# A change to a kernel

A Trainium2 kernel in raw Bass. Each change is traced through the code before it is run; then its result is given, and at the end why.

## The inputs

From the reference program:

~~~python
D_MODEL = 1024
BATCH = 1
SEQ = 256
DEPTH = 1
CTX_LEN = 256
GRID_W = 64
D_FOURIER = D_MODEL // 2
FOURIER_GROUPS = 4
FOURIER_GROUP_DIM = D_FOURIER // FOURIER_GROUPS
D_REC = D_MODEL - D_FOURIER
REC_HEADS = 4
REC_HEAD_DIM = D_REC // REC_HEADS
CHUNK = 64
SUB_CHUNK = 16
N_EXPERTS = 16
EC_CAPACITY_FACTOR = 2
D_EXPERT = 2816
NORM_EPS = 1e-6
D_IN = D_FOURIER + 5 * D_REC
N_ADA = 6
HEAD_DIM = 64
N_ATTN_HEADS = (D_MODEL // 2) // HEAD_DIM
ATTN_WIDTH = N_ATTN_HEADS * HEAD_DIM
MOBA_BLOCK = 256
MOBA_TOPK = 3
Q_CHUNK = 128
SGU_WIDTH = D_MODEL // 2
N_SGU_GROUPS = 8
SGU_GROUP_DIM = SGU_WIDTH // N_SGU_GROUPS
SGU_CHUNK = 128
D_FF = 4 * D_MODEL
N_MOD = 6
IN_WIDTH = 3 * ATTN_WIDTH + 2 * SGU_WIDTH + 2 * D_MODEL
EPS = 1e-6
_first_inputs = second_inputs
_narrow_inputs = second_inputs
DEPTH_3 = 2
N_ATT_HEADS = 8
ATT_WIDTH = N_ATT_HEADS * HEAD_DIM
N_CONV_GROUPS = 8
CONV_WIDTH = 512
MIX_WIDTH = ATT_WIDTH + CONV_WIDTH
IN_COLS = 4 * ATT_WIDTH + 4 * CONV_WIDTH
def setup_inputs(seed=0):
    out = dict(first_inputs(seed))
    for name, value in second_inputs(seed + 1).items():
        if name != "x":
            out[name + "_2"] = value
    for name, value in third_inputs(seed + 2).items():
        if name != "x":
            out[name + "_3"] = value
    return out
def setup_inputs(seed=0):
    import zlib
    import numpy as np
    out = dict(_drawn_inputs(seed))
    spreads = {}
    factors = {'ctx': 2.885,
     'c_ctx': 3.389,
     'g_mix': 4.074,
     'lb_logits': 3.625,
     'g_rec': 7.449,
     'g_ffn': 3.747,
     'b_ada_3': 8.0,
     'pre_norm_g_3': 7.95,
     'rel_bias_3': 8.0,
     'post_norm_g_3': 8.0}
    for name, (base, spread) in spreads.items():
        noise = np.random.default_rng([zlib.crc32(name.encode()), seed]).standard_normal(out[name].shape)
        drawn = base * np.exp(spread * noise) if base else spread * noise
        out[name] = jnp.asarray(drawn.astype(out[name].dtype))
    for name, factor in factors.items():
        out[name] = (out[name] * factor).astype(out[name].dtype)
    return out
~~~

## The kernel

This version passes the check below. Parts that the changes do not touch are left out, as marked.

~~~python
from contextlib import ExitStack
import numpy as np
import concourse.bass as bass
from concourse import mybir
F32 = mybir.dt.float32
F32R = mybir.dt.float32r
I32 = mybir.dt.int32
ALU = mybir.AluOpType
ACT = mybir.ActivationFunctionType
AX_X = mybir.AxisListType.X
P = 128
T = 256
NT = T // P
D = 1024
KD = D // P
EPS = 1e-6
HEADS = 4
# ... lines 18 to 20 left out
CG = 4
FJ = F_EXP // CG
FC = F_EXP // P
ATT = 8
# ... lines 25 to 52 left out
def constants():
    out = np.zeros((P, NCONST), np.float32)
    def put(name, a):
        at, k = CCOL[name]
# ... lines 57 to 60 left out
    put("ones", np.ones((P, P)))
# ... lines 62 to 69 left out
    put("slots", np.broadcast_to(np.arange(1, SLOTS + 1), (P, SLOTS)))
# ... lines 71 to 82 left out
    count = sum(((n <= w // 2) & (n % d == 0)).astype(int) for w, d in ((128, 1), (512, 4), (2048, 16)))
    offsets = np.zeros((33, 512), np.float32)
    offsets[bucket, np.arange(off.size)] = 1.0
    offsets[32, :off.size] = np.where(count > 0, np.log(np.maximum(count, 1)), NEG)
# ... lines 87 to 105 stand in the diff
UCOL = T + 2
class Plan:
    def __init__(self):
        self.n = 0
# ... lines 110 to 112 left out
        self.before = {}
# ... lines 114 to 141 left out
    def split(self, u, col, w, done=None):
        self.splits.append(dict(u=u, col=col, w=w, done=done))
        return len(self.splits) - 1
    def dense(self, cols, kinds, turned=(), after=lambda i: None, flips=(), spare=(), order=None, pieces_of=None):
        pieces = []
        n = 0
        while n < cols // P:
            inside = any(a <= n < b for a, b in turned)
            end = min([cols // P] + [a for a, _ in turned if a > n])
            k = 2 if inside else min(WCOL // P, end - n)
            pieces.append((n, k, inside))
            n += k
        units = []
        for n, k, inside in [pieces[i] for i in order or range(len(pieces))]:
            first = pieces_of if not units else None
            u = self.unit(0 if first else 1)
            todo = [(n, which) for which in kinds(n)] if inside else \
                [e for i in range(n, n + k)
                 for e in [(i, which) for which in kinds(i)] + [(name, t) for m, name in flips if m == i for t in range(NT)]]
            parts = [self.split(u, i * P, k * P) for i in range(k)]
            for i, s in enumerate(parts if first else ()):
                self.splits[s]["landed"] = f"{first}{i}"
            assert not inside or parts[0] % 2 == 0
            items = [self.block(u, i == len(todo) - 1, flip=m, t=which) if isinstance(m, str) else
                     self.block(u, i == len(todo) - 1, n=m, turned=inside, src=which, col=(m - n) * P, s=parts[m - n])
                     for i, (m, which) in enumerate(todo)]
            assert "flip" not in items[-1]
            for it in items:
                it["bank"] = it["b"] % 4
                it["free"] = it["b"] - 3
            if len(units) == 1:
                for it, bank in zip(items[1:], spare):
                    it["bank"] = bank
                    it["free"] = 0
            for it in [it for it in items if "s" in it]:
                for j in range(2 if inside else 1):
                    self.splits[it["s"] + j]["done"] = it["done"]
            units.append(dict(u=u, c0=n * P, w=k * P, items=items))
            after(len(units) - 1)
        return units
# ... lines 182 to 187 left out
                   if "flip" not in it and it["n"] <= n < it["n"] + (2 if it["turned"] else 1))
def flipped_by(units, name):
    return 1 + max(it["b"] for g in units for it in g["items"] if it.get("flip") == name)
def build(nc, inp, scratch, out):
# ... lines 192 to 198 stand in the diff
    out1 = plan.dense(D, lambda n: ["cat"])
    o0, o1, o2 = [plan.where[g["u"]] for g in out1]
    ada[4] += [plan.unit(at=s) for s in (spare, o0, o1, o2, spare, o0, o1)]
    exp_cycle = (11, 7, 9, 8, 10, 6, 4, o2, spare, o0, o1, 5)
    exp0, pe0 = plan.n, plan.counts["unit_used"]
    for i in range(EXPERTS * EXP_UNITS):
        plan.unit(at=exp_cycle[i % SLOTS_ALL])
    assert EXP_UNITS % SLOTS_ALL == 0
    in2 = plan.dense(4608, lambda n: ["lat"], flips=[(FLIP_AT, "v"), (21, "vs")], spare=(6, 7), pieces_of="in2_first")
    proj2 = []
    for c0 in range(0, D, WCOL):
# ... lines 210 to 212 left out
        proj2.append(dict(u=u, c0=c0, w=w, items=[
            plan.block(u, n == ns[-1] and s == 1, n=n, col=n * P - c0, src=s) for s in (0, 1) for n in ns]))
    out2 = plan.dense(D, lambda n: ["merged"])
    ff1 = plan.dense(FF, lambda n: ["lat"], spare=(6, 7))
    ff2 = []
    for c0 in range(0, D, WCOL):
        w = min(WCOL, D - c0)
        us = []
        for _ in range(FF // D):
            us.append(plan.unit())
        ns = range(c0 // P, (c0 + w) // P)
        at = []
# ... lines 225 to 234 left out
    for _ in range(LAYERS3):
# ... lines 236 to 239 left out
    ctx = ExitStack()
    with ctx:
        sems = {}
        def S(name):
            if name not in sems:
                sems[name] = ctx.enter_context(nc.semaphore(name))
            return sems[name]
        w_ready = [S(f"w_ready{i}") for i in range(SLOTS_ALL)]
        def sb(name, shape, dt=F32):
            return ctx.enter_context(nc.sbuf_tensor(name, shape, dt))[:]
        with nc.sbuf_tensor("ring", [P, RING, UNIT], F32) as ring_t:
            ring = ring_t[:]
        ring_lo = sb("ring_lo", [P, RING, UNIT], F32R)
        with nc.sbuf_tensor("w_hi_raw", [P, HI * KD * P], F32) as w_raw_t:
# ... lines 254 to 260 left out
        mod = sb("mod", [P, 6, 24])
        modc = sb("modc", [P, 24])
        scl = sb("scl", [P, 8, 8])
        rs = sb("rs", [P, HEADS * T])
# ... lines 265 to 268 left out
        tail = sb("tail", [P, 776 + 1024])
        TMP = tail[:, 0:3 * UCOL].rearrange("p (a b) -> p a b", a=3)
        VF = tail[:, 776:776 + 1024].rearrange("p (a b) -> p a b", a=4)
        def arena_parts(name, at, n):
            with nc.sbuf_tensor(name + "_before", [P, at], F32):
                with nc.sbuf_tensor(name, [P, n], F32R) as part:
# ... lines 275 to 280 left out
        arena = sb("arena", [P, 26 * 1024 + 64])
        ps = ctx.enter_context(nc.psum_tensor("ps", [P, 8, 512], F32))
        def ar(at, *shape):
            n = 1
            for s in shape:
                n *= s
            a = arena[:, at:at + n]
            if len(shape) == 2:
                a = a.rearrange("p (a b) -> p a b", a=shape[0])
            if len(shape) == 3:
                a = a.rearrange("p (a b c) -> p a b c", a=shape[0], b=shape[1])
            return a
# ... lines 293 to 295 left out
        ident, ones = C("ident"), C("ones")
        def V(name, n=0, k=1):
            return vec[:, VCOL[name] + n:VCOL[name] + n + k]
        K1 = 1024
        SQ = ar(0, KD, T)
        XN = ar(2 * K1, KD, T)
        H = ar(4 * K1, KD, T)
        CTX = ar(6 * K1, KD, T)
        HC = ar(8 * K1, KD, T)
# ... lines 305 to 340 left out
        SIL = tail[:, 0:FJ].rearrange("p (a b) -> p a b", a=2)
        HID = tail[:, FJ:2 * FJ]
        YE = tail[:, 2 * FJ:2 * FJ + 256]
        SELCUR = rs[:, 832:832 + NT * SLOTS].rearrange("p (t s) -> p t s", t=NT)
        AFFCUR = rs[:, 896:896 + NT]
        AFF = rs[:, 512:544].rearrange("p (t e) -> p t e", t=NT)
        POST = rs[:, 544:576].rearrange("p (t e) -> p t e", t=NT)
        ONE = rs[:, 576:832]
        RELB = ar(22 * K1 + 512, ATT, P // ATT)
# ... lines 350 to 356 stand in the diff
        THIRD = (ar(5 * K1, 1024), tail[:, 776:776 + 1024], over("dft_cos", 0, 1024), over("levels", 0, 1024))
        SLOT = [ring[:, i, :] for i in range(RING)] + \
            [w_raw[:, 0:UNIT]] + [ar(i * K1, UNIT) for i in (4, 20, 23, 8, 11, 14, 17)]
        QA2 = ar(2 * K1, 4, T)
# ... lines 361 to 371 left out
        WS = ar(20 * K1, ATT, P)
        GS = ar(21 * K1, 512)
        BS = ar(21 * K1 + 512, 4, P)
        MG = H
# ... lines 376 to 384 left out
        BIAS = ar(18 * K1, ATT, NT * T)
        MIX3 = ar(15 * K1, KD, T)
        CAT3 = ar(0, KD, T)
        X_HI = x_parts[:, 0:2 * K1].rearrange("p (k t) -> p k t", k=KD)
        X_LO = x_parts[:, 2 * K1:4 * K1].rearrange("p (k t) -> p k t", k=KD)
        C_HI = ctx_parts[:, 0:2 * K1].rearrange("p (k t) -> p k t", k=KD)
        C_LO = ctx_parts[:, 2 * K1:4 * K1].rearrange("p (k t) -> p k t", k=KD)
# ... lines 392 to 412 left out
        block = ctx.enter_context(nc.Block())
        @block.sync
        def _(sp):
            def load(u, dst, src):
                if plan.before[u] is not None:
                    name, n = plan.used[plan.before[u]]
                    sp.wait_ge(S(name), n)
                sp.dma_start(dst, src).then_inc(w_ready[plan.where[u]], 16)
            def load_ada(p, which=range(KD)):
                w, h = [(inp["w_ada"][0], 0), (inp["w_ada"][0], 1), (inp["w_ada_2"][0], 0),
                        (inp["w_ada_2"][0], 1), (inp["w_ada_3"][0], 0), (inp["w_ada_3"][1], 0)][p]
                n = ADA_FIRST if p == 0 else ADA_PASS
                for kc in which:
                    u = ada[p][kc]
                    load(u, slot(u, n), w[kc * P:(kc + 1) * P, h * ADA_PASS:h * ADA_PASS + n])
            def load_dense(units, w, after=lambda i: None):
                view = w.rearrange("(k p) n -> p k n", p=P)
                for i, g in enumerate(units):
                    load(g["u"], slot(g["u"], KD, g["w"]), view[:, :, g["c0"]:g["c0"] + g["w"]])
                    after(i)
# ... lines 433 to 441 stand in the diff
            def thirds_until(item):
                while third_at[0] < len(THIRD_AT) and (third_at[0] < len(THIRD1) or
                                                       THIRD_AT[third_at[0] - len(THIRD1)][0] <= item):
                    n = third_at[0]
                    _, c, k = THIRD_AT[n]
                    c0 = ADA_PASS + 1024 * c if c < THIRDS else ADA_FIRST
                    if n >= len(THIRD1):
                        sp.wait_ge(S("first_used"), n - len(THIRD1) + 1)
                    sp.dma_start(THIRD1[n % len(THIRD1)], inp["w_ada"][0][k * P:(k + 1) * P, c0:c0 + 1024]).then_inc(
                        S(f"first_in{n % len(THIRD1)}"), 16)
                    third_at[0] += 1
# ... lines 453 to 458 stand in the diff
                    sp.dma_start(WR[:], inp["w_router"][0].rearrange("(k p) e -> p k e", p=P)).then_inc(S("late_in"), 16)
            load_dense(in1, inp["w_in"][0], after_in1)
            for kc in range(RING):
                if 5 + kc < len(used_item):
                    thirds_until(used_item[5 + kc] - 1)
                load_ada(2, [kc])
            assert third_at[0] == len(THIRD_AT)
            load_ada(2, range(RING, KD))
            load_ada(3)
            load_dense(out1, inp["w_out"][0])
            gate = inp["w_exp_gate"].rearrange("a e (k p) f -> (a e) p k f", p=P)
            up = inp["w_exp_up"].rearrange("a e (k p) f -> (a e) p k f", p=P)
            down = inp["w_exp_down"].rearrange("a e (p c) d -> (a e) p (c d)", p=P)
# ... lines 472 to 479 left out
            def used(u):
                name, n = plan.used[u]
                sp.wait_ge(S(name), n)
            sp.wait_ge(S("kt"), 4)
            load_expert(0)
            load_ada(4, range(1))
            sp.wait_ge(S("level"), LEVELS + 1)
            load_expert(2)
            sp.wait_ge(S("qk_ready"), LEVELS)
            sp.wait_ge(S("bias_stored"), 16 * ATT)
            load_expert(1)
            sp.wait_ge(S("s0"), 2)
            load_expert(3)
            sp.wait_ge(S("o_done"), HEADS)
            load_expert(4)
            load_ada(4, range(1, 2))
            sp.wait_ge(S("x_split"), 3 * KD)
# ... lines 497 to 501 left out
            sp.wait_ge(S("h_turned"), 1)
# ... lines 503 to 507 left out
            sp.wait_ge(S(used_by[0]), used_by[1])
# ... lines 509 to 516 left out
            for g in proj2:
                dst = slot(g["u"], 2, 4, g["w"])
# ... lines 519 to 524 left out
            def load_thirds(which):
                for n in which:
                    k, c = divmod(n, THIRDS)
                    if n >= len(THIRD):
                        sp.wait_ge(S("third_used"), n - len(THIRD) + 1)
                    sp.dma_start(THIRD[n % len(THIRD)], w_third[k * P:(k + 1) * P, 1024 * c:1024 * c + 1024]).then_inc(
# ... lines 531 to 538 left out
            for c in range(0, KD, 2):
                sp.wait_ge(S("x_final"), c + 2)
                sp.dma_start(out[:, c:c + 2, :], X[:, c:c + 2, :]).then_inc(S("stored"), 16)
            sp.wait_ge(S("stored"), 16 * KD // 2)
        @block.tensor
        def _(pe):
            def unit_ready(u):
                pe.wait_ge(w_ready[plan.where[u]], plan.ready[u])
            def count(ins, name):
                ins.then_inc(S(name), 1)
# ... lines 549 to 560 left out
            def first_unit(kc):
                u = ada[0][kc]
                unit_ready(u)
                for j in range(CG):
                    m = pe.matmul(ps[32 * j:32 * j + 32, 6, :], conds[:, kc, :], slot(u, CG, 512)[:, j, :],
                                  start=(kc == 0), stop=(kc == KD - 1), skip_group_check=True)
                count(m, "unit_used")
# ... lines 568 to 574 left out
            def gate_sum():
                pe.wait_ge(S("brow_out"), 1)
                pe.wait_ge(S("first_used"), 1 + max(n for n, (_, c, _) in enumerate(THIRD_AT) if c == THIRDS))
                for q in range(KD):
                    m = pe.matmul(ps[:, 5, q:q + 1], ACC1[THIRDS][:, P * q:P * q + P], ones[:, 0:1],
                                  start=True, stop=True, skip_group_check=True)
                count(m, "gate_summed")
            def ada_sum(p, acc, by, n):
                pe.wait_ge(S("rows_out"), p)
                pe.wait_ge(S(by), n)
                for i in range(2):
                    for j in range(CG):
                        a = ADA_J * j + ADA_J // 2 * i
                        b = a + ADA_J // 2
                        while a < b:
                            c, o = divmod(a, 1024)
                            w = min(b - a, 1024 - o)
                            at = a - ADA_J * j - ADA_J // 2 * i
                            m = pe.matmul(ps[32 * j:32 * j + 32, 6 + i, at:at + w], ones[:, 0:32],
                                          acc[c][:, o:o + w], start=True, stop=True, skip_group_check=True)
                            a += w
                count(m, "ada_summed")
# ... lines 597 to 601 left out
                for q in range(6):
                    m = pe.matmul(ps[:, 4, 16 * q:16 * q + 16], rows[:, q // 3, P * (q % 3):P * (q % 3) + P], pick,
                                  start=True, stop=True, skip_group_check=True)
                count(m, "turned")
# ... lines 606 to 618 stand in the diff
                            m = pe.matmul(ps[:, it["bank"], 0:a.shape[-1]], w, a, start=(n == 0 and j == 0),
                                          stop=(n == KD - 1 and j == 2), skip_group_check=True)
                        if n == KD - 1:
                            count(m, "unit_used" if it["last"] else "block_done")
                        each(n, i)
            def flip(it, ready):
                pe.wait_ge(S("evacuated"), max(it["free"], ready))
# ... lines 626 to 628 left out
            def dense_blocks(units, src, first, after=lambda i: None, ready="x_split", each=lambda k, i: None,
                             order=range(KD)):
                for gi, g in enumerate(units):
                    lo = slot(g["u"], KD, g["w"], of=ring_lo)
                    if gi == 0:
                        k_outer(g, lo, src, first, ready, each, order)
# ... lines 635 to 640 left out
                    for it in g["items"]:
# ... lines 642 to 645 left out
                        pe.wait_ge(S("w_split"), it["s"] + (2 if it["turned"] else 1))
                        if it["b"] >= 4:
                            pe.wait_ge(S("evacuated"), it["free"])
# ... lines 649 to 668 left out
            def dense(units, order=range(KD)):
                for _ in dense_blocks(units, lambda it: (X_HI, X_LO), split_input(), order=order):
                    pass
# ... lines 672 to 680 left out
            def column_sums(two):
                sums[0] += KD - 1
                pe.wait_ge(S("sum1"), sums[0])
                m = pe.matmul(ps[:, 5, 0:T], ones, SQ[:, 0, :], start=True, stop=True)
                if two:
                    sums[1] += KD
                    pe.wait_ge(S("sum2"), sums[1])
                    m = pe.matmul(ps[:, 5, T:2 * T], ones, SUM2, start=True, stop=True)
                norms[0] += 1
                count(m, "summed")
# ... lines 691 to 695 left out
            norms = [0]
            squares = [0]
            def sum_squares(sq=SQ):
                norms[0] += 1
                squares[0] += KD
                for c in range(KD):
# ... lines 702 to 714 stand in the diff
            split_input()
            def in1_src(it):
                if it["src"] == "lat":
                    return X_HI, X_LO
                pe.wait_ge(S("x_split"), 2 * KD)
# ... lines 720 to 731 stand in the diff
            pe.wait_ge(S("evacuated"), in1[-1]["items"][-1]["b"] + 1)
            todo = [(2, k) for k in range(KD)] + [(3, k) for k in range(KD)]
            def fill(k):
                for _ in range(k):
                    if todo:
                        p, kc = todo.pop(0)
                        ada_unit(p, kc)
                        if kc == KD - 1:
# ... lines 740 to 748 left out
            for g in range(HEADS):
                for i, w in enumerate(("dft_cos", "dft_sin")):
# ... lines 751 to 927 left out
            def attention(rest, units, QA, KA):
                for _ in range(QKV):
                    next(rest)
                def scores(c):
                    n = heads_done[0] + 2 * c
                    if c == 0:
                        pe.wait_ge(S("evacuated"), out_by(units, 7))
# ... lines 935 to 951 left out
                def values(c):
                    n = heads_done[0] + 2 * c
                    pe.wait_ge(S("pt_out"), n + 2)
                    if c == 0:
                        pe.wait_ge(S("evacuated"), flipped_by(units, "v"))
# ... lines 957 to 982 left out
            pe.wait_ge(S("evacuated"), in2[-1]["items"][-1]["b"] + 1)
# ... lines 984 to 991 left out
            for g in proj2:
                unit_ready(g["u"])
                w = slot(g["u"], 2, 4, g["w"])
                for it in g["items"]:
                    pe.wait_ge(S("evacuated"), it["b"] - 3)
                    pe.wait_ge(S("sgu_read" if it["src"] == 0 else "sgo"), 1)
# ... lines 998 to 1004 left out
            for i, g in enumerate(ff2):
                for b, u in enumerate(g["us"]):
                    lo = slot(u, KD, g["w"], of=ring_lo)
                    pe.wait_ge(S("ff_split"), KD * (b + 1))
                    for it, (_, s) in zip(g["items"], g["at"][b]):
                        pe.wait_ge(S("w_split"), s + 1)
                        if b == 0:
                            pe.wait_ge(S("evacuated"), it["b"] - 3)
# ... lines 1013 to 1028 left out
        def _(act):
            made = {}
            def link(ins, name):
                made[name] = made.get(name, 0) + 1
                ins.then_inc(S(name), 1)
                act.wait_ge(S(name), made[name])
            def mark(ins, name):
                made[name] = made.get(name, 0) + 1
                ins.then_inc(S(name), 1)
# ... lines 1038 to 1044 left out
            def high_parts(end, group_end="end"):
                while split_next[0] < min(end, starts[group_end]):
                    s = split_next[0]
                    c = plan.splits[s]
                    if "landed" in c:
                        act.wait_ge(S(c["landed"]), 16)
                    else:
                        act.wait_ge(w_ready[plan.where[c["u"]]], plan.ready[c["u"]])
                    if s >= HI:
                        act.wait_ge(S(plan.splits[s - HI]["done"][0]), plan.splits[s - HI]["done"][1])
                    mark(act.activation(w_hi[:, s % HI, :, :], slot(c["u"], KD, c["w"])[:, :, c["col"]:c["col"] + P],
                                        ACT.Copy), "w_high")
                    split_next[0] += 1
            group = ["out1"]
            def evacuate(it, dst, func=ACT.Copy, scale=1.0):
                if "s" in it:
                    high_parts(it["s"] + HI, group[0])
                act.wait_ge(S(it["done"][0]), it["done"][1])
                src = ps[:, it["b"] % 4, 0:T]
                if it.get("turned"):
                    src = ps[:, it["b"] % 4, :].rearrange("p (t n) -> p t n", t=NT)
                mark(act.activation(dst, src, func, scale=scale), "evacuated")
            raised = [0]
            def evacuate_scaled(it, dst, func=ACT.Identity, scale=1.0):
# ... lines 1069 to 1071 left out
                at = T if scale == 1.0 else T + 1
                mark(act.activation(dst, TMP[:, it["b"] % 3, 0:T], func, scale=scale,
                                    bias=TMP[:, it["b"] % 3, at:at + 1]), "evacuated")
            def raise_x(s_col, c, name, value):
                act.wait_ge(S(name), value)
                mark(act.activation(U_HI[:, c, 0:T], X[:, c, :], ACT.Copy, scale=col(s_col, c)), "u_high")
                mark(act.activation(SQ[:, c, :], X[:, c, :], ACT.Square), "x_squared")
            def roots(two, units=None):
                if units is not None:
                    high_parts(units[0]["items"][0]["s"] + HI + 1, group[0])
                root_no[0] += 1
                act.wait_ge(S("mean_square"), root_no[0])
                mark(act.activation(rs[:, 0:T], rs[:, 0:T], ACT.Sqrt), "rooted")
                if units is not None:
                    high_parts(units[0]["items"][0]["s"] + HI + 2, group[0])
# ... lines 1087 to 1090 left out
            def root():
                root_no[0] += 1
                act.preload_act_table(ACT.Sqrt)
                act.wait_ge(S("mean_square"), root_no[0])
                mark(act.activation(rs[:, 0:T], rs[:, 0:T], ACT.Sqrt), "rooted")
            def modulate(dst, shift, src=XN, rooted=False, high=None):
                norm_no[0] += 1
                k = norm_no[0]
                if not rooted:
                    root()
# ... lines 1101 to 1107 stand in the diff
                        mark(act.activation(dst[:, c, :], src[:, c, :], ACT.Identity, scale=scl[:, a, c:c + 1],
                                            bias=shift[:, c:c + 1]), "modulated")
                        if high is not None:
                            mark(act.activation(high[:, c, :], src[:, c, :], ACT.Identity, scale=scl[:, a, c:c + 1],
                                                bias=shift[:, c:c + 1]), "x_high")
            act.wait_ge(S("vec_in"), 16)
            act.wait_ge(S("conds_zero"), 1)
            act.activation(conds[:, :, 0:4].rearrange("p k c -> p c k"),
                           vec[:, 0:32].rearrange("p (c k) -> p c k", c=4), ACT.Silu).then_inc(S("conds_ready"), 1)
# ... lines 1117 to 1123 stand in the diff
            def bias_rows():
                act.wait_ge(S("brow"), 1)
                link(act.activation(BROW[:, 0:511], ps[:, 5, 0:511], ACT.Copy), "brow_out")
            def bias_row(h):
# ... lines 1128 to 1140 stand in the diff
                for it in g["items"]:
                    n, lat = it["n"], it["src"] == "lat"
                    if n < 4:
                        evacuate(it, U[:, n, :])
                    elif n < 8:
                        evacuate(it, Q[:, n - 4, :], ACT.Silu)
                    elif n < 12:
                        evacuate(it, (VT if lat else VC)[:, :, P * (n - 8):P * (n - 8) + 2 * P])
                    elif n < 20:
# ... lines 1150 to 1158 stand in the diff
                        bias_row(done - BROW_AT - 1)
                    if done == SUM_AT:
                        rows_out(1)
                    done += 1
            act.wait_ge(S("dft_feat"), 1)
            mark(act.activation(ar(2 * K1, 4, 512), ps[:, 0:4, :], ACT.Copy), "dft_out")
            act.wait_ge(S("dft_tok"), 1)
            mark(act.activation(Z, ps[:, 0:4, 0:T], ACT.Copy), "z_out")
            act.wait_ge(S("fourier"), 1)
            mark(act.activation(CAT[:, 0:HEADS, :], ps[:, 0:4, 0:T], ACT.Copy), "fourier_out")
            for i in range(4):
                act.wait_ge(S("kt"), i + 1)
                k = 4 * (i % 2)
                mark(act.activation(KT[:, i // 2, k:k + 4, :], ps[:, 5, :].rearrange("p (g d) -> p g d", g=4),
                                    ACT.Copy), "kt_out")
                if i == 0:
                    rows_out(2)
            for i in range(2):
                act.wait_ge(S("s0"), i + 1)
                mark(act.activation(S0[:, 4 * i:4 * i + 4, :], ps[:, 5, :].rearrange("p (g d) -> p g d", g=4),
                                    ACT.Copy), "s0_out")
# ... lines 1180 to 1182 left out
            high_parts(starts["out1"] + 3)
            act.preload_act_table(ACT.Sqrt)
            act.wait_ge(S("o_mean"), 1)
            mark(act.activation(rs[:, 0:NT * HEADS], rs[:, 0:NT * HEADS], ACT.Sqrt), "o_rooted")
            for g in out1:
                for it in g["items"]:
                    high_parts(it["s"] + HI, group[0])
                    act.wait_ge(S("evacuated"), it["b"] + 1)
# ... lines 1191 to 1208 left out
            def gates_out(e):
                act.wait_ge(S("gates"), e + 1)
                act.wait_ge(S("scattered"), e + 1)
                act.activation(PGCUR, ps[:, 6, 0:T], ACT.Copy).then_inc(S("pgcur"), 1)
            def gathered_out(e):
                act.wait_ge(S("gathered"), e + 1)
                act.activation(XCUR, ps[:, 5, 0:KD * SLOTS].rearrange("p (k s) -> p k s", k=KD),
                               ACT.Copy).then_inc(S("xcur"), 1)
            def result(e):
                act.wait_ge(S("unit_used"), e * EXP_UNITS + (pe0 + EXP_UNITS))
                act.wait_ge(S("scattered"), e + 1)
                act.activation(YE, ps[:, 4, 0:T], ACT.Copy).then_inc(S("ye"), 1)
# ... lines 1221 to 1235 left out
            act.dma_start(WS, inp["w_sgu"]).then_inc(S("sgu_in"), 16)
            act.dma_start(GS, inp["g_sgu"]).then_inc(S("sgu_in"), 16)
            act.dma_start(BS, inp["b_sgu"]).then_inc(S("sgu_in"), 16)
            roots(True, in2)
            def flip_out(it):
                act.wait_ge(S(it["done"][0]), it["done"][1])
# ... lines 1242 to 1263 left out
            def gating_norm(h):
                if h == 3:
                    act.wait_ge(S("evacuated"), flipped_by(in2, "vs"))
# ... lines 1267 to 1273 left out
            def softmax_exp(rest, units, between=lambda h: None):
                def exp(n):
                    act.wait_ge(S("row_max"), n + 1)
                    for t in range(NT):
                        mark(act.activation(SC[:, n % 2, T * t:T * t + T], SC[:, n % 2, T * t:T * t + T], ACT.Exp,
                                            bias=small[:, 48 + 2 * (n % 2) + t:49 + 2 * (n % 2) + t],
# ... lines 1280 to 1319 left out
            for g in ff1:
                for it in g["items"]:
                    evacuate_scaled(it, HFF[:, it["n"], :], ACT.Relu)
                    act.wait_ge(S("evacuated"), it["b"] + 1)
# ... lines 1324 to 1337 left out
            for l in range(LAYERS3):
# ... lines 1339 to 1371 left out
                for g in out3[l]:
                    if g is out3[l][-1]:
                        act.preload_act_table(ACT.Sqrt)
                    for it in g["items"]:
                        n = it["n"]
                        high_parts(it["s"] + HI)
                        act.wait_ge(S(it["done"][0]), it["done"][1])
                        mark(act.activation(SQ[:, n, :], ps[:, it["b"] % 4, 0:T], ACT.Square), "x_squared")
                        mark(act.activation(MIX3[:, n, :], ps[:, it["b"] % 4, 0:T], ACT.Copy,
                                            scale=col(MIX_COL + l, n)), "evacuated")
                roots(False)
        @block.vector
        def _(dve):
            made = {}
            def link(ins, name="dve_step"):
                made[name] = made.get(name, 0) + 1
                ins.then_inc(S(name), 1)
                dve.wait_ge(S(name), made[name])
            def waits(name, n):
                dve.wait_ge(S(name), n)
            tt, ts, stt = dve.tensor_tensor, dve.tensor_scalar, dve.scalar_tensor_tensor
            norms = [0]
            split_next = [0]
            group = ["out1"]
            def low_parts(end, group_end=None):
                while split_next[0] < min(end, starts[group_end or group[0]]):
                    s = split_next[0]
                    c = plan.splits[s]
                    at = slice(c["col"], c["col"] + P)
                    waits("w_high", s + 1)
                    tt(slot(c["u"], KD, c["w"], of=ring_lo)[:, :, at], slot(c["u"], KD, c["w"])[:, :, at],
                       w_hi[:, s % HI, :, :].bitcast(F32), ALU.subtract).then_inc(S("w_split"), 1)
                    split_next[0] += 1
# ... lines 1405 to 1407 left out
            def square(c, src):
                link(tt(SQ[:, c, :], src[:, c, :], src[:, c, :], ALU.mult), "squared")
            def normalise(src, dst=XN, then=lambda c: None, chunks=True):
                norms[0] += 1
                k = norms[0]
                if before:
                    waits(*before.pop())
                waits("summed", k)
                r = rs[:, 0:T]
                link(ts(r, ps[:, 5, 0:T], 1.0 / D, EPS, ALU.mult, ALU.add), "mean_square")
                waits("rooted", k)
                link(dve.reciprocal(r, r))
                for c in range(KD + 2 if chunks else 0):
                    if c < KD:
                        link(tt(dst[:, c, :], src[:, c, :], r, ALU.mult), "normed")
                    if c >= 2:
                        then(c - 2)
            split_no = [0]
# ... lines 1426 to 1428 left out
            def low_modulated(c, x=H, hi=X_HI, lo=X_LO):
                split_no[0] += 1
                waits("x_high", split_no[0])
                low(x, hi, lo, c)
# ... lines 1433 to 1453 left out
            def mod_in(p):
                waits("turned", p + 1)
                bias = [V("b_ada", 0, 24), V("b_ada", 24, 24), V("b_ada_2", 0, 24), V("b_ada_2", 24, 24),
                        V("b_ada_3", 0, 24), V("b_ada_3", 24, 24)][p]
                k = 24
                if p == 0:
                    k = 16
                    bias = bias[:, 0:k]
                v = ps[:, 4, 0:4 * k].rearrange("p (q j c) -> p j q c", q=k // CG, j=CG)
                bias = bias.rearrange("p (j q) -> p j q", j=CG)
# ... lines 1464 to 1468 left out
            def mark(ins, name):
                made[name] = made.get(name, 0) + 1
                ins.then_inc(S(name), 1)
# ... lines 1472 to 1514 left out
            def row_roots(two, units=None):
# ... lines 1516 to 1518 left out
                waits("summed", norms[0])
# ... lines 1520 to 1526 left out
                waits("rooted", norms[0])
                link(dve.reciprocal(rs[:, 0:T], rs[:, 0:T]))
            scaled_rows = [0]
            def scale_rows(it):
                waits(*it["done"])
                waits("evacuated", it["b"] - 2)
                mark(tt(TMP[:, it["b"] % 3, :], ps[:, it["bank"], 0:UCOL], R, ALU.mult), "row_scaled")
            first_norms = [0]
            def first_norm(i, gain):
# ... lines 1536 to 1539 left out
                if 5 <= i < 5 + KD:
                    c = i - 5
                    mark(stt(X[:, c, :], X[:, c, :], V(gain, c), R_FIRST, ALU.mult, ALU.mult), "x_normed")
            def update(it, gate):
                waits(*it["done"])
                dve.scalar_tensor_tensor(X[:, it["n"], :], ps[:, it["b"] % 4, 0:T], gate[:, it["n"]:it["n"] + 1],
                                         X[:, it["n"], :], ALU.mult, ALU.add).then_inc(S("evacuated"), 1)
            def residual(units, gate):
                for g in units:
                    for it in g["items"]:
                        update(it, gate)
                        low_parts(it["s"] + HI)
                        add_square(it["n"])
            link(dve.memset(conds[:], 0.0), "conds_zero")
            waits("vec_in", 16)
            waits("small_in", 16)
            lg = V("lb_logits", 0, 16)
# ... lines 1557 to 1602 stand in the diff
                        add_to(ACC1[c], THIRD1[n % len(THIRD1)], k, 0, "first", n, len(THIRD1), prior)
                if i == GATE_AT + 1:
                    waits("gate_summed", 1)
                    link(tt(mod[:, 0, 16:24], ps[:, 5, 0:KD], V("b_ada", 16, KD), ALU.add))
            waits("evacuated", in1[-1]["items"][-1]["b"] + 1)
            link(dve.memset(AT, 0.0))
            for g in range(8):
                link(ts(FG[:, g, :], FG[:, g, :], small[:, 8 + g:9 + g], small[:, g:g + 1], ALU.mult, ALU.add))
            link(ts(KG, FG, -1.0, 1.0, ALU.mult, ALU.add))
# ... lines 1612 to 1616 left out
            def level_out(n, level):
                waits("level", n + 1)
                base = 2 * (n % 2)
                if level < LEVELS:
                    mask = C("levels")[:, P * level:P * level + P].bitcast(I32)
                    for t in range(NT):
                        link(dve.copy_predicated(AT[:, t, :, P * t:P * t + P],
                                                 mask.unsqueeze(1).broadcast_to([P, HEADS, P]),
# ... lines 1625 to 1665 left out
            root = rs[:, 0:NT * HEADS]
# ... lines 1667 to 1710 left out
            with dve.Fori(0, EXPERTS - 1) as e:
# ... lines 1712 to 1717 left out
                tt(moe, moe, ps[:, 4:8, :], ALU.add).then_inc(S("acc_done"), 1)
# ... lines 1719 to 1827 left out
            for i, g in enumerate(proj2):
                if i > 0:
                    low_parts(starts["out2"] + 2 * i - 1, "ff1")
                for it in g["items"]:
                    waits("evacuated", it["b"] + 1)
# ... lines 1833 to 1888 left out
            for l in range(LAYERS3):
# ... lines 1890 to 1897 left out
                def gate(c, by, n, name="dve_step"):
                    waits("evacuated", out_by(in3[l], n + c))
# ... lines 1900 to 1904 left out
                def convolve(h):
                    if h == 5:
                        waits("zp_zero", 1)
                        waits("evacuated", out_by(in3[l], 27))
# ... lines 1909 to 1941 left out
                waits("evacuated", out3[l][-1]["items"][-1]["b"] + 1)
# ... lines 1943 to 1956 left out
        def _(pool):
            made = {}
            def link(ins, name="pool_step"):
                made[name] = made.get(name, 0) + 1
                ins.then_inc(S(name), 1)
                pool.wait_ge(S(name), made[name])
            pool.wait_ge(S("lb_ready"), 1)
            pool.wait_ge(S("first_used"), len(THIRD_AT))
            pool.wait_ge(S("evacuated"), in1[-1]["items"][-1]["b"] + 1)
# ... lines 1966 to 2006 left out
            pool.wait_ge(S("evacuated"), out_by(in3[0], 0))
            link(pool.memset(ZP, 0.0), "zp_zero")
def kernel(**inputs):
# ... lines 2010 to 2016 left out
    const, offsets = constants()
# ... lines 2018 to 2031 left out
    inp = {n: nc.dram_tensor("in_" + n, v.shape, mybir.dt.from_np(v.dtype), kind="ExternalInput").ap()
# ... lines 2033 to 2038 left out
~~~

## The check

Each version is built for the chip and then run in the instruction-level simulator with its race detector on. The run must end, and the outputs must be finite and agree with the reference within bounds. A version can fail by a data race, a semaphore race, a deadlock, NaN or inf, wrong values, a read of memory that it has not written, or a refusal by the build. The simulator fills memory that was never written with NaN and refuses most reads of bytes that still belong to an earlier tile.

## Change 1, to the kernel above

~~~diff
--- before.py
+++ after.py
@@ -87,19 +87,19 @@
     return out, offsets
 SLOTS_ALL = 12
 CYCLE = (2, 3, 1, 0)
-BROW_AT = 4
+IN1_ORDER = (0, 1, 2, 8, 7, 3, 4, 5, 6)
+BROW_AT = 7
 THIRDS = ADA_PASS // 1024
 ADA_FIRST = 2048
-THIRD_AT = sorted([(3 + n, n % THIRDS, n // THIRDS) for n in range(THIRDS * KD)] +
-                  [(i, THIRDS, k) for k, i in enumerate((8, 9, 10, 11, 14, 17, 20, 23))])
-GATE_AT = 26
-SUM_AT = 29
+THIRD_AT = sorted([(9 + 17 * n // 24, n % THIRDS, n // THIRDS) for n in range(THIRDS * KD)] +
+                  [(i, THIRDS, k) for k, i in enumerate((26, 26, 27, 28, 28, 29, 30, 30))])
+GATE_AT = 30
+SUM_AT = 28
 QKV = 10
 FLIP_AT = 13
 FIRST_HEAD = 6
 TAIL = 1
-CTX_STEP = 2
-CTX_ITEMS = KD // CTX_STEP
+CTX_AT = (2, 3, 4, 5, 6, 7, 8, 9)
 PAIRS = ATT // 2
 IN3_ORDER = (0, 1, 2, 3, 4, 5, 6, 8, 9, 7, 10)
 OUT3_ORDER = (0, 1, 2, 4, 5, 6, 7, 3)
@@ -192,7 +192,7 @@
     plan = Plan()
     ada = [[plan.unit() for _ in range(KD)]]
     ada.append(None)
-    in1 = plan.dense(3072, lambda n: ["lat", "ctx"] if 8 <= n < 20 else ["lat"], [(8, 12)])
+    in1 = plan.dense(3072, lambda n: ["lat", "ctx"] if 8 <= n < 20 else ["lat"], [(8, 12)], order=IN1_ORDER)
     ada += [[plan.unit() for _ in range(KD)] for _ in range(2)]
     spare = CYCLE[(plan.turn + 3) % RING]
     ada.append([plan.unit(at=spare)])
@@ -350,7 +350,7 @@
         OFFS = ar(25 * K1 + 512, 512)
         REL = ar(22 * K1, ATT)
         BROW = ar(25 * K1, 512)
-        ACC1 = (ar(0, 1024), ar(K1, 1024), ar(23 * K1, 1024), ar(22 * K1, 1024))
+        ACC1 = (ar(0, 1024), ar(K1, 1024), ar(23 * K1, 1024), tail[:, 0:1024])
         THIRD1 = (ar(12 * K1, 1024), ar(13 * K1, 1024), ar(16 * K1, 1024), ar(17 * K1, 1024))
         ROWS0 = rows.rearrange("p a b -> p (a b)")[:, 0:512]
         ACC = tuple(ar((2 + i) * K1, 1024) for i in range(THIRDS))
@@ -433,9 +433,6 @@
             sp.dma_start(X[:], inp["xT"]).then_inc(S("x_in"), 16)
             sp.dma_start(vec[:], inp["vec"]).then_inc(S("vec_in"), 16)
             sp.dma_start(const[:, 0:2 * P], inp["const"][:, 0:2 * P]).then_inc(S("small_in"), 16)
-            sp.dma_start(CTX, inp["ctxT"]).then_inc(S("x_in"), 16)
-            sp.dma_start(REL[0:33, :], inp["rel"]).then_inc(S("rel_in"), 16)
-            sp.dma_start(OFFS[0:33, :], inp["offsets"]).then_inc(S("rel_in"), 16)
             load_ada(0)
             third_at = [0]
             used_item = [max(i for i, it in enumerate(in1_items) if it["u"] == g["u"]) for g in in1]
@@ -453,6 +450,10 @@
             def after_in1(i):
                 if i >= RING - 1:
                     thirds_until(used_item[i - RING + 1])
+                if i == 0:
+                    sp.dma_start(CTX, inp["ctxT"]).then_inc(S("ctx_in"), 16)
+                    sp.dma_start(REL[0:33, :], inp["rel"]).then_inc(S("rel_in"), 16)
+                    sp.dma_start(OFFS[0:33, :], inp["offsets"]).then_inc(S("rel_in"), 16)
                 if i == 2:
                     sp.dma_start(const[:, 2 * P:], inp["const"][:, 2 * P:]).then_inc(S("const_in"), 16)
                     sp.dma_start(WF, inp["w_fourier"][0].rearrange("g c d -> c g d")).then_inc(S("late_in"), 16)
@@ -606,13 +607,13 @@
             def parts(hi, lo, x_hi, x_lo):
                 return (hi, x_hi), (lo, x_hi), (hi, x_lo)
             def k_outer(g, lo, src, first, ready, each, order):
-                for it in g["items"]:
-                    pe.wait_ge(S("w_split"), it["s"] + 1)
-                    if it["b"] >= 4:
-                        pe.wait_ge(S("evacuated"), it["free"])
                 for n, k in enumerate(order):
                     pe.wait_ge(S(ready), first + n + 1)
                     for i, it in enumerate(g["items"]):
+                        if n == 0:
+                            pe.wait_ge(S("w_split"), it["s"] + 1)
+                            if it["b"] >= 4:
+                                pe.wait_ge(S("evacuated"), it["free"])
                         x = [a[:, k, :] for a in src(it)]
                         wl = lo[:, k, it["col"]:it["col"] + P]
                         for j, (w, a) in enumerate(parts(w_hi[:, it["s"] % HI, k, :], wl, *x)):
@@ -702,13 +703,15 @@
                     pe.wait_ge(S("squared"), squares[0] - KD + c + 1)
                     m = pe.matmul(ps[:, 5, 0:T], ones, sq[:, c, :], start=(c == 0), stop=(c == KD - 1))
                 count(m, "summed")
+            def context_sum():
+                norms[0] += 1
+                pe.wait_ge(S("ctx_sum"), 3)
+                m = pe.matmul(ps[:, 5, 0:T], ones, SQ[:, 0, :], start=True, stop=True)
+                count(m, "summed")
             pe.wait_ge(S("small_in"), 16)
             sum_squares()
             pe.wait_ge(S("conds_ready"), 1)
-            for kc in range(4):
-                first_unit(kc)
-            sum_squares()
-            for kc in range(4, KD):
+            for kc in range(KD):
                 first_unit(kc)
             first_turn()
             lat = split_input()
@@ -720,12 +723,15 @@
                 return C_HI, C_LO
             pe.wait_ge(S("mod_ready"), 1)
             for i, _ in enumerate(dense_blocks(in1, in1_src, lat)):
+                if i == 0:
+                    context_sum()
                 if i == GATE_AT:
                     gate_sum()
                 if i == SUM_AT:
-                    ada_sum(1, ACC1, "first_used", len(THIRD_AT))
+                    ada_sum(1, ACC1, "first_used", 1 + max(n for n, (_, c, _) in enumerate(THIRD_AT) if c < THIRDS))
                 if i == BROW_AT:
                     pe.wait_ge(S("relb"), 1)
+                    pe.wait_ge(S("mean_square"), 2)
                     m = pe.matmul(ps[:, 5, 0:511], RELB[0:33, :, :], OFFS[0:33, 0:511], start=True, stop=True)
                     count(m, "brow")
             turn(1)
@@ -1101,7 +1107,7 @@
                 act.wait_ge(S("scale_ready"), k)
                 a = k % 8
                 for c in range(KD):
-                    act.wait_ge(S("normed"), KD * (k - 1) + c + 1)
+                    act.wait_ge(S("normed"), KD * (k - 2) + c + 1)
                     if shift is None:
                         mark(act.activation(dst[:, c, :], src[:, c, :], ACT.Copy, scale=scl[:, a, c:c + 1]), "scaled")
                     else:
@@ -1117,7 +1123,6 @@
             act.wait_ge(S("lb_sub"), 1)
             mark(act.activation(small[:, 16:32], small[:, 0:16], ACT.Exp), "lb_exp")
             root()
-            root()
             name, n = plan.used[ada[0][KD - 1]]
             act.wait_ge(S(name), n)
             mark(act.activation(ROWS0, ps[:, 6, :], ACT.Copy), "rows_out")
@@ -1128,13 +1133,18 @@
                 r = P // ATT
                 act.dma_start(scratch[h:h + 1, 0:P * 512].rearrange("a (r c j) -> (a r) c j", r=r, j=512)[:, :, 0:511],
                               BROW[r * h:r * h + r, 0:511].unsqueeze(1).broadcast_to([r, ATT, 511])).then_inc(S("bias_stored"), 16)
-            def high_modulated(which, c):
-                src, dst = ((H, X_HI), (HC, C_HI))[which]
-                act.wait_ge(S("h_chunk"), KD * which + c + 1)
-                mark(act.activation(dst[:, c, :], src[:, c, :], ACT.Copy), "x_high")
-            high_parts(starts["in1"] + 3)
+            def high_modulated(c):
+                act.wait_ge(S("h_chunk"), c + 1)
+                mark(act.activation(X_HI[:, c, :], H[:, c, :], ACT.Copy), "x_high")
+            def high_context(c):
+                act.wait_ge(S("ctx_scaled"), c + 1)
+                mark(act.activation(C_HI[:, c, :], HC[:, c, :], ACT.Identity, bias=modc[:, c:c + 1]), "x_high")
             for c in range(KD):
-                high_modulated(0, c)
+                high_parts(starts["in1"] + min(c + 1, 3))
+                high_modulated(c)
+            act.wait_ge(S("ctx_in"), 16)
+            for i in range(2):
+                mark(act.activation(SQ[:, 4 * i:4 * i + 4, :], CTX[:, 4 * i:4 * i + 4, :], ACT.Square), "ctx_squared")
             norm_no[0] += 2
             done = 0
             for g in in1:
@@ -1150,9 +1160,11 @@
                         evacuate(it, (FG if lat else FGC)[:, n - 12, :], ACT.Sigmoid)
                     else:
                         evacuate(it, SG[:, n - 20, :], ACT.Silu)
-                    if done < CTX_ITEMS:
-                        for c in range(CTX_STEP):
-                            high_modulated(1, CTX_STEP * done + c)
+                    if done == 0:
+                        root()
+                    for c, at in enumerate(CTX_AT):
+                        if at == done:
+                            high_context(c)
                     if done == BROW_AT:
                         bias_rows()
                     if BROW_AT < done <= BROW_AT + ATT:
@@ -1557,46 +1569,50 @@
             link(tt(small[:, 32:40], lg[:, 0:8], lg[:, 8:16], ALU.max))
             link(tt(small[:, 0:8], lg[:, 0:8], small[:, 32:40], ALU.subtract))
             link(tt(small[:, 8:16], lg[:, 8:16], small[:, 32:40], ALU.subtract), "lb_sub")
-            waits("x_in", 32)
+            waits("x_in", 16)
             for c in range(KD):
                 square(c, X)
-            waits("rel_in", 32)
-            link(dve.tensor_copy(RELB[0:33, :, :], REL[0:33, :].unsqueeze(2).broadcast_to([33, ATT, P // ATT])), "relb")
             waits("lb_exp", 1)
             link(tt(small[:, 32:40], small[:, 16:24], small[:, 24:32], ALU.add))
             link(dve.reciprocal(small[:, 40:48], small[:, 32:40]))
             link(tt(small[:, 0:8], small[:, 16:24], small[:, 40:48], ALU.mult))
             link(ts(small[:, 8:16], small[:, 0:8], -1.0, 1.0, ALU.mult, ALU.add), "lb_ready")
             normalise(X)
-            for c in range(KD):
-                square(c, CTX)
-            normalise(CTX, CTX, chunks=False)
-            low_parts(starts["in1"] + 2)
             mod_in(0)
             scale_columns(V("g_mix", 0, 8), mod[:, 0, 8:16])
             scale_columns(V("g_mix", 0, 8), modc[:, 8:16])
-            shift_scale = ((mod[:, 0, 0:8], scl[:, 1, :]), (modc[:, 0:8], scl[:, 2, :]))
-            def modulate_chunk(which, c):
-                src, dst = ((XN, H), (CTX, HC))[which]
-                shift, scale = shift_scale[which]
-                link(ts(dst[:, c, :], src[:, c, :], scale[:, c:c + 1], shift[:, c:c + 1], ALU.mult, ALU.add), "h_chunk")
-            modulate_chunk(0, 0)
-            modulate_chunk(0, 1)
-            low_parts(starts["in1"] + 3)
+            def modulate_chunk(c):
+                link(ts(H[:, c, :], XN[:, c, :], scl[:, 1, c:c + 1], mod[:, 0, c:c + 1], ALU.mult, ALU.add), "h_chunk")
+            def scale_context(c):
+                link(stt(HC[:, c, :], CTX[:, c, :], scl[:, 2, c:c + 1], rs[:, 0:T], ALU.mult, ALU.mult), "ctx_scaled")
+            def low_context(c):
+                split_no[0] += 1
+                waits("x_high", split_no[0])
+                link(stt(C_LO[:, c, :], HC[:, c, :], modc[:, c:c + 1], C_HI[:, c, :].bitcast(F32), ALU.add, ALU.subtract),
+                     "x_split")
+            modulate_chunk(0)
+            modulate_chunk(1)
             for c in range(KD):
+                low_parts(starts["in1"] + min(c + 1, 3))
                 if c + 2 < KD:
-                    modulate_chunk(0, c + 2)
+                    modulate_chunk(c + 2)
                 low_modulated(c, H, X_HI, X_LO)
             for i, it in enumerate(in1_items):
                 low_parts(it["s"] + HI)
-                if i < CTX_ITEMS:
-                    chunks = range(CTX_STEP * i, CTX_STEP * i + CTX_STEP)
-                    for c in chunks:
-                        link(tt(CTX[:, c, :], CTX[:, c, :], rs[:, 0:T], ALU.mult), "normed")
-                    for c in chunks:
-                        modulate_chunk(1, c)
-                    for c in chunks:
-                        low_modulated(c, HC, C_HI, C_LO)
+                if i == 0:
+                    waits("ctx_squared", 2)
+                    for k in (4, 2, 1):
+                        link(tt(SQ[:, 0:k, :], SQ[:, 0:k, :], SQ[:, k:2 * k, :], ALU.add), "ctx_sum")
+                    normalise(CTX, chunks=False)
+                if i == 4:
+                    waits("rel_in", 32)
+                    link(dve.tensor_copy(RELB[0:33, :, :], REL[0:33, :].unsqueeze(2).broadcast_to([33, ATT, P // ATT])),
+                         "relb")
+                for c, at in enumerate(CTX_AT):
+                    if at == i:
+                        scale_context(c)
+                    if at + 1 == i:
+                        low_context(c)
                 for n, (at, c, k) in enumerate(THIRD_AT):
                     if at == i:
                         prior = [m + 1 for m, (_, d, j) in enumerate(THIRD_AT) if d == c and j == k - 1]
~~~

### Trace

1. Hunks in diff order.
 - Constants: IN1_ORDER added, BROW_AT 7, THIRD_AT 9..25 plus gate entries 26..30, GATE_AT 30, SUM_AT 28, and CTX_AT for CTX_STEP/CTX_ITEMS.
 - `in1` gets `order=IN1_ORDER`.
 - ACC1[3] moves from `ar(22 * K1, 1024)` to `tail[:, 0:1024]`.
 - Sync queue: the CTX, REL and OFFS loads move behind in1 unit 0; CTX signals `ctx_in`.
 - `k_outer`: the per-item waits move inside the n == 0 trip.
 - PE: `context_sum` (bank 5, SQ chunk 0) replaces the second `sum_squares`; `ada_sum` gets a smaller count; brow also waits `mean_square` 2.
 - ACT: `normed` offset k-2, one `root()` moved to item 0, `high_context`, and squares of CTX into SQ.
 - DVE: `scale_context`, `low_context`, folded sums, relb at item 4.

2. Item order. Nine indices imply pieces of three column blocks: (0,3),(3,3),(6,2),(8,2),(10,2),(12,3),(15,3),(18,3),(21,3).
 - The new order gives items 0-2, 3-5, 6-7, then n=21..23 as 8-10, n=18..20 as 11-15, the turned pairs as 16-17 and 18-19, n=12..14 as 20-25 and n=15..17 as 26-31: 32 in all.
 - `assert not inside or parts[0] % 2 == 0`: 3+3+2+3+3 = 14 splits precede the first turned piece and 16 the second. Both are even, as in1 holds the first splits.
 - `used_item` becomes 2,5,7,10,15,17,19,25,31, still rising.

3. Does a ctx block run before its input? The first ctx item is 12 (n=18), and PE waits `x_split` at 2*KD = 16.
 - DVE runs `scale_context(c)` at items 2..9 and `low_context(c)` at 3..10.
 - ACT runs `high_context(c)` at items 2..9, waiting `ctx_scaled` c+1.
 - At i=3, DVE first does low_parts, whose high parts ACT makes in evacuate(3), after `high_context(0)`. That needs only `ctx_scaled` 1 from i=2. `low_context(0)` then needs `x_high` 9, which is already issued.
 - The last is i=10 with `x_high` 16. Eight lat and eight context increments make 16. No cycle.

4. The context norm. ACT waits `ctx_in` 16 (one DMA) and writes SQ twice.
 - PE's earlier reads of SQ are over: ACT's first `root()` waited `mean_square` 1, which DVE issues after `summed` 1.
 - DVE waits `ctx_squared` 2 and folds 4, 2, 1 with linked adds; PE waits `ctx_sum` 3 and reads SQ chunk 0.
 - The fold output equals its in0 exactly, and both inputs start on partition 0. PE writes bank 5 after DVE's first read of it, since `ctx_sum` is later in DVE's linked order.
 - DVE waits `summed` 2, writes `mean_square` 2, then waits `rooted` 2 from ACT's root after evacuating item 0. That evacuation needs PE item 0 only, and splits from units 0 and 1.
 - CTX is read by DVE without its own `ctx_in` wait, but `ctx_squared` 2 carries ACT's wait.

5. Counts after removal.
 - `squared`: 8 on DVE, and PE's `squares[0]` also advances by 8 less.
 - `normed`: eight increments fewer; ACT's first later modulate has k=3 after `norm_no[0] += 2`, so KD*(3-2)+c+1 = 9.., right.
 - `norms` is 2 on PE and DVE; roots are 2. `x_in` is now X alone, and DVE waits 16.

6. Prologue interleave. ACT at c: high_parts(min(c+1,3)), then `h_chunk` c+1. DVE has made chunks 0 and 1, does low_parts of the same count, then chunk c+2, then low_modulated(c).
 - Each waits only on an earlier step of the other. `k_outer` still waits `w_split` for every item before that item's first matmul, so the weights stay guarded.

7. Bank 5 and the bias row. At PE i=7 `brow` waits `relb` (DVE i=4, after `rel_in` 32) and `mean_square` 2, so the mean's reader is done.
 - ACT reads it at done 7. `gate_sum` at 30 waits `brow_out`, and DVE reads at i=31, which exists. The bias rows go out at items 8..15.

8. Thirds: can the loader lock? THIRD_AT has 24 entries at 9..25 and 8 at 26..30.
 - First trip: after unit 3, four loads without a wait. DVE item 9 uses n=0,1, item 10 n=2, item 11 n=3,4.
 - n=4..6 are issued after unit 6 (`used_item[3]` = 10), which needs only unit 2's slot, items 6-7.
 - Middle: after unit 7, item 15 admits n up to 13, waiting on DVE item 15 at most. Taking HI as 4 (its line is left out), low_parts there reaches split 16, in unit 6, already loaded. Unit 8 then waits unit 4, item 15.
 - Last: thirds_until(24) admits n through 26, enough for items 26 and 27; thirds_until(30) admits 27..31, since every n-4 entry lies at 28 or below. The assert of 32 holds. Nothing waits on a later DVE item.

9. Sums. `ada_sum` at i=28 waits `first_used` 24: every c<3 entry sits at 25 or earlier. ACT takes rows at done 28, after PE block 28, whose bank needs evacuations only through item 24. `gate_sum` at 30 waits 32, supplied at DVE i=30. Banks 6/7 and 5 do not meet.

10. Memory reuse.
 - ACC1[0] and ACC1[1] lie on SQ, but are first written at item 9, after `summed` 2.
 - ACC1[3] in tail covers TMP and part of VF. Its life is items 26..31, closed by `gate_summed`. The printed users of tail come in later phases, behind in1.
 - Does early SG (items 8-10) land on something live? SG's address is left out. Moving ACC1[3] off 22K fits SG living there, and REL/RELB are then dead: evacuation 8 waits a PE block issued after `brow`.
 - CTX now lives to item 9 and HC to item 10, while U, Q and SG are written. Their addresses are left out, so this stays open; no printed line shows an overlap.

11. Operands. `stt` with scalars `scl[:, 2, c:c+1]` and `modc[:, c:c+1]` is all SBUF. The Trainium skill's VectorE page allows per-partition scalars, and its warning about inputs starting in different quadrants does not apply. C_LO = (HC + shift) - C_HI uses the same sum that ACT rounded, so the values hold. The ACT square of CTX is plain fp32.

12. Weighing. The riskiest new access is the early SG evacuation and the longer life of CTX/HC against unseen arena offsets. For SG, the wait of evacuation 8 behind `brow` closes the only reuse the lines suggest. Semaphore counts, loader progress and bank 5 all close. The forecast is a pass, with a race in the arena as the residual risk.

Verdict before the run: it passes the check (chance of passing: 76 in 100).

### Result

The version passed the check. It also gave the right result on a Trainium2 chip.

## Why change 1 passed

A near version failed with a data race:

~~~text
RaceCondition: Single-core race (core 0)
WRITE(arena) without proper synchronization with prior op WRITE(arena) that updates first_in1 to 128, but this WRITE only waited on first_in1 >= 112. The prior op is SDMA packets on HWDGE queue of SP (qSPDynamicHW) engines 0,1,2,3,4,5,6,7,8,9,10,11,12,13,14,15 (#58 on engine 0).
Prior Instruction I-152 :  SP DMACopy wait:S[first_used]>=26 out=[dt.float32@arena_set+13312:[[26688, 128], [1, 1024]]] in=[dt.float32@in_w_ada_set+3934208:[[6144, 128], [1, 1024]]] queue=qSPDynamicHW mode=Copy oob_is_err=True cce_op=AluOpType.bypass single_packet=False ant_dge_precooked=True  update:S[first_in1]+=16
[cut]
~~~

From that version to this one:

~~~diff
--- before.py
+++ after.py
@@ -92,8 +92,8 @@
 THIRDS = ADA_PASS // 1024
 ADA_FIRST = 2048
-THIRD_AT = sorted([(11 + 3 * n // 4, n % THIRDS, n // THIRDS) for n in range(THIRDS * KD)] +
-                  [(i, THIRDS, k) for k, i in enumerate((28, 29, 29, 30, 31, 32, 33, 34))])
-GATE_AT = 34
-SUM_AT = 31
+THIRD_AT = sorted([(9 + 17 * n // 24, n % THIRDS, n // THIRDS) for n in range(THIRDS * KD)] +
+                  [(i, THIRDS, k) for k, i in enumerate((26, 26, 27, 28, 28, 29, 30, 30))])
+GATE_AT = 30
+SUM_AT = 28
 QKV = 10
 FLIP_AT = 13
@@ -351,5 +351,5 @@
         REL = ar(22 * K1, ATT)
         BROW = ar(25 * K1, 512)
-        ACC1 = (ar(0, 1024), ar(K1, 1024), ar(23 * K1, 1024), ar(22 * K1, 1024))
+        ACC1 = (ar(0, 1024), ar(K1, 1024), ar(23 * K1, 1024), tail[:, 0:1024])
         THIRD1 = (ar(12 * K1, 1024), ar(13 * K1, 1024), ar(16 * K1, 1024), ar(17 * K1, 1024))
         ROWS0 = rows.rearrange("p a b -> p (a b)")[:, 0:512]
@@ -729,5 +729,5 @@
                     gate_sum()
                 if i == SUM_AT:
-                    ada_sum(1, ACC1, "first_used", len(THIRD_AT))
+                    ada_sum(1, ACC1, "first_used", 1 + max(n for n, (_, c, _) in enumerate(THIRD_AT) if c < THIRDS))
                 if i == BROW_AT:
                     pe.wait_ge(S("relb"), 1)
~~~

The riskiest place is the schedule that consumes the third loads. DVE adds an entry only when `if at == i` inside `for i, it in enumerate(in1_items)`, and in1 has 32 items, 0 to 31 (8 + 4 + 16 + 4). Here the last entry is at 30, so all 32 loads are consumed: `first_used` reaches 32, `gate_sum` runs at 30, and DVE reads its result at `GATE_AT + 1`, 31.

The near version put gate entries at 28, 29, 29, 30, 31, 32, 33, 34. The last three (n = 29, 30, 31) never match an item, yet the loader still issues them. The message names n = 29: `first_used` >= 26, offset 13312 = 13·1024 (`THIRD1[1]`), and weight offset 640·6144 + 2048, gate chunk 5. It is the eighth load of that buffer, raising `first_in1` to 128; the last consumed one, n = 25, stops at 112.

A later arena write is therefore not ordered behind the DMA, though the message cuts the second instruction.

The rule comes from the message and code, and the Trainium skill's DMA page agrees: only the full completion count shows that data landed.

The trace in hindsight. The forecast was right. Step 2's count of 32 items, with steps 7 to 9 placing the last entry's work at 30 and its result where "DVE reads at i=31, which exists", decided it; step 8 also showed that the loader cannot lock. Step 8 takes HI as 4, whose line is left out, and RING is read off the code without its line. Step 10 guesses that SG lives at 22K and leaves CTX and HC open against U, Q and SG; the simulator pass shows no race or wrong value from these, but not their addresses.

To carry over. When a schedule keyed to loop indices is retimed, check that every entry, and any index plus one, falls inside the loop that consumes it: a load that is issued but never consumed leaves its buffer's next writer without a wait, unless another wait covers that load.
